# A change to a kernel

A Trainium2 kernel in Tile. Each change is traced through the code before it is run; then its result is given, and at the end why.

## The inputs

From the reference program:

~~~python
D_MODEL = 1024
BATCH = 1
SEQ = 512
DEPTH = 1
CHUNK = 64
N_MEM = 256
EPS = 1e-6
NEG_INF = -1e30
N_NORMS = 6
BRANCH_DIM = D_MODEL // 2
N_BRANCH = 3
HEAD_DIM = 64
A_Q_HEADS = BRANCH_DIM // HEAD_DIM
A_KV_HEADS = 2
A_GROUP = A_Q_HEADS // A_KV_HEADS
A_Q_DIM = A_Q_HEADS * HEAD_DIM
A_KV_DIM = A_KV_HEADS * HEAD_DIM
WINDOW = 128
WINDOW_CHUNKS = WINDOW // CHUNK
ATT_BLOCK = 128
SGU_CHUNK = 128
SGU_GROUPS = 4
SGU_DIM = BRANCH_DIM
SGU_GROUP_DIM = SGU_DIM // SGU_GROUPS
POOL_WINDOWS = (2, 4, 8, 16)
POOL_GROUPS = 4
POOL_DIM = BRANCH_DIM
POOL_GROUP_DIM = POOL_DIM // POOL_GROUPS
IN_SIZES = (A_Q_DIM, A_KV_DIM, A_KV_DIM, SGU_DIM, SGU_DIM, POOL_DIM, N_BRANCH * D_MODEL)
IN_DIM = A_Q_DIM + 2 * A_KV_DIM + 2 * SGU_DIM + POOL_DIM + N_BRANCH * D_MODEL
MEM_HEADS = 4
MEM_HEAD_DIM = 128
MEM_DIM = MEM_HEADS * MEM_HEAD_DIM
D_FF = 4 * D_MODEL
kernel_name = "hybrid_gated_parallel_streaming_trunk"
_drawn_inputs = setup_inputs
def setup_inputs(seed: int = 0) -> dict:
    key = jax.random.key(seed)
    ks = jax.random.split(key, 20)
    f32 = jnp.float32
    def dense(k, shape, fan_in):
        return jax.random.normal(k, shape, f32) * (fan_in ** -0.5)
    return {
        "x": jax.random.normal(ks[0], (BATCH, SEQ, D_MODEL), f32),
        "mem": jax.random.normal(ks[1], (BATCH, N_MEM, D_MODEL), f32),
        "g_norm": 1.0 + 0.1 * jax.random.normal(ks[2], (DEPTH, N_NORMS, D_MODEL), f32),
        "g_mem": 1.0 + 0.1 * jax.random.normal(ks[3], (DEPTH, D_MODEL), f32),
        "w_in": dense(ks[4], (DEPTH, D_MODEL, IN_DIM), D_MODEL),
        "attn_sinks": 0.5 * jax.random.normal(ks[5], (DEPTH, A_Q_HEADS), f32),
        "w_spatial": dense(ks[6], (DEPTH, SGU_GROUPS, SGU_CHUNK, SGU_CHUNK), SGU_CHUNK),
        "b_spatial": 1.0 + 0.1 * jax.random.normal(ks[7], (DEPTH, SGU_GROUPS, SGU_CHUNK), f32),
        "g_sgu": 1.0 + 0.1 * jax.random.normal(ks[8], (DEPTH, SGU_DIM), f32),
        "w_pool": dense(ks[9], (DEPTH, POOL_GROUPS, POOL_GROUP_DIM, POOL_GROUP_DIM), POOL_GROUP_DIM),
        "pool_scale": 1.0 + 0.1 * jax.random.normal(ks[10], (DEPTH, POOL_DIM), f32),
        "w_branch": dense(ks[11], (DEPTH, N_BRANCH, BRANCH_DIM, D_MODEL), BRANCH_DIM),
        "w_out": dense(ks[12], (DEPTH, D_MODEL, D_MODEL), D_MODEL),
        "w_q_mem": dense(ks[13], (DEPTH, D_MODEL, MEM_DIM), D_MODEL),
        "w_kv_mem": dense(ks[14], (DEPTH, D_MODEL, 2 * MEM_DIM), D_MODEL),
        "w_o_mem": dense(ks[15], (DEPTH, MEM_DIM, D_MODEL), MEM_DIM),
        "w_up": dense(ks[16], (DEPTH, D_MODEL, D_FF), D_MODEL),
        "w_down": dense(ks[17], (DEPTH, D_FF, D_MODEL), D_FF),
    }
def setup_inputs(seed=0):
    import zlib
    import numpy as np
    out = dict(_drawn_inputs(seed))
    spreads = {}
    factors = {'attn_sinks': 23.983}
    for name, (base, spread) in spreads.items():
        noise = np.random.default_rng([zlib.crc32(name.encode()), seed]).standard_normal(out[name].shape)
        drawn = base * np.exp(spread * noise) if base else spread * noise
        out[name] = __import__('jax').numpy.asarray(drawn.astype(out[name].dtype))
    for name, factor in factors.items():
        out[name] = (out[name] * factor).astype(out[name].dtype)
    return out
~~~

## The kernel

This version passes the check below. Parts that the changes do not touch are left out, as marked.

~~~python
import math
from contextlib import ExitStack
import numpy as np
import concourse.bass as bass
import concourse.tile as tile
from concourse import mybir
from concourse._compat import with_exitstack
F32 = mybir.dt.float32
F32R = mybir.dt.float32r
AF = mybir.ActivationFunctionType
ALU = mybir.AluOpType
AX = mybir.AxisListType
P = 128
D = 1024
S = 512
NT = S // P
KD = D // P
HALF = 256
M = 256
EPS = 1e-6
NEG = -8e30
NSLOT, NHALF, NBIG = 29, 9, 8
# ... lines 23 to 27 left out
UPK, UP0 = 4, 6
NPAIR = 4
# ... lines 30 to 35 left out
T_GATE = T_PC + 4
T_BR = T_GATE + 24
T_OUT = T_BR + 12
T_QM = T_OUT + 8
T_KM = T_QM + 4
T_VM = T_KM + 4
T_OM = T_VM + 4
T_UP = T_OM + 4
T_DN = T_UP + 32
START = (T_K, T_V, T_Q)
N_W = T_DN + 32
C_ID, C_MA, C_M0, C_RC = 0, 128, 384, 640
C_N = 656
# ... lines 49 to 55 stand in the diff
    sl = ctx.enter_context(tc.tile_pool(name="sl", bufs=1))
    pp = ctx.enter_context(tc.tile_pool(name="pp", bufs=8, space=bass.MemoryType.PSUM))
    cs = per.tile([P, C_N], F32, name="cs")
    vc = per.tile([P, V_N], F32, name="vc")
    ident = cs[:, C_ID:C_ID + P]
    ones = per.tile([P, 1], F32, name="ones")
    mhalf = per.tile([P, 4], F32, name="mhalf")
    nc.vector.memset(ones, 1.0)
    nc.vector.memset(mhalf, -0.5)
    def slot(name, dt=F32, shape=None):
        return sl.tile(shape or [P, S], dt, name=name, tag="slot", bufs=NSLOT)
    late = []
    def half(name):
        return late[0].tile([P, HALF], F32, name=name, tag="half", bufs=NHALF)
    def tiny(name):
        return sl.tile([P, 4], F32, name=name, tag=name, bufs=3)
    def pair(name, shape=None):
        return slot(name + "h", F32R, shape), slot(name + "l", F32R, shape)
    def pair_of(pool, name):
        return tuple(pool.tile([P, S], F32R, name=name + z, tag="act", bufs=2 * KD) for z in "hl")
    def bank(name="ps"):
        return pp.tile([P, 512], F32, name=name, tag="ps")
    keep = tc.keep_in_program_order
    def mm(*args, **kw):
        keep(nc.tensor.matmul(*args, **kw))
    def turn(o, i):
        keep(nc.tensor.transpose(o, i, ident))
    wdma = {}
    nparts = [0]
    def parts_of(name, shape=None):
        nparts[0] += 1
        pool, n = (late[0], NMORE) if late and nparts[0] % 4 == 0 else (wp, NRING)
        return tuple(pool.tile(shape or [P, 1024], F32R, name=f"w{c}{name}", tag=f"w{c}", bufs=n) for c in ("hi", "lo"))
    def wraw(i):
        return wp.tile([P, 1024], F32, name=f"wraw{i}", tag="wraw", bufs=2)
    def wtiles(i):
        return wraw(i), *parts_of(i)
    def wtile(i, fence=()):
        raw, hi, lo = wtiles(i)
        wdma[i] = nc.sync.dma_start(raw, wst[i]).ins
        with ExitStack() as c:
            for ins in fence:
                c.enter_context(tc.issue_after(ins))
            split(hi, lo, raw)
        return hi, lo
    def after(i, dst, src):
        with tc.issue_after(wdma[i]):
            nc.sync.dma_start(dst, src)
    def free(ins):
        return ins
    def split(hi, lo, src, order=free):
        return (order(nc.scalar.copy(hi, src)).ins,
                order(nc.vector.tensor_tensor(lo, src, hi.bitcast(F32), op=ALU.subtract)).ins)
    def split_scaled(hi, lo, src, g, order=free):
        order(nc.scalar.activation(hi, src, AF.Identity, scale=g))
        order(nc.vector.scalar_tensor_tensor(lo, src, g, hi.bitcast(F32), op0=ALU.mult, op1=ALU.subtract))
    def mm3(o, a, b, first, last):
        mm(o, lhsT=a[0], rhs=b[0], start=first, stop=False)
        mm(o, lhsT=a[0], rhs=b[1], start=False, stop=False)
        mm(o, lhsT=a[1], rhs=b[0], start=False, stop=last)
    def blk(w, j, n=P):
        return tuple(z[:, j * n:(j + 1) * n] for z in w)
    def cut(act, lo, hi):
        return tuple(z[:, lo:hi] for z in act)
    def halfcut(hf):
        return hf * HALF, (hf + 1) * HALF
    def gemm(w, act, j0, nk, ps, lo=0, hi=S):
        for k in range(nk):
            mm3(ps, blk(w, j0 + k), cut(act[k], lo, hi), k == 0, k == nk - 1)
    def sqacc(sacc, src, first, n, eng=None, order=free):
        if first:
            order(nc.scalar.activation(sacc, src, AF.Square))
        else:
            sq = half("sq") if n == HALF else slot("sq")
            order(nc.scalar.activation(sq, src, AF.Square))
            order((eng or nc.vector).tensor_tensor(sacc, sacc, sq, op=ALU.add))
    class Rstd:
        def __init__(self, sacc, n, dim=D):
            self.t = n // P
            ps = bank()
            for i in range(self.t):
                mm(ps[:, i:i + 1], lhsT=sacc[:, i * P:(i + 1) * P], rhs=ones, start=True, stop=True)
            ms, self.rs = tiny("ms"), sl.tile([P, 4], F32, name="rs", tag="rs", bufs=4)
            nc.vector.tensor_scalar(ms[:, :self.t], ps[:, :self.t], 1.0 / dim, EPS, op0=ALU.mult, op1=ALU.add)
            nc.gpsimd.tensor_tensor(self.rs[:, :self.t], ms[:, :self.t], mhalf[:, :self.t], op=ALU.pow)
        def spread(self):
            ps = bank()
            for i in range(self.t):
                mm(ps[:, i * P:(i + 1) * P], lhsT=self.rs[:, i:i + 1].broadcast_to([P, P]), rhs=ident,
                   start=True, stop=True)
            return ps[:, :self.t * P]
        def copied(self):
            n = self.t * P
            t = half("rb") if n == HALF else slot("rb")
            self.end = nc.vector.tensor_copy(t, self.spread()).ins
            return t
    with ExitStack() as c1:
        a = c1.enter_context(tc.tile_pool(name="a", bufs=1))
        def whole(name, dt=F32, shape=None):
            return a.tile(shape or [P, 4, HALF], dt, name=name, tag="s", bufs=8)
        rows2 = [a.tile([P, 2, S], F32, name=f"xr{i}", tag="wq", bufs=4) for i in range(4)]
        prob = {0: whole("s0")}
        warm, ps = slot("warm"), bank()
        nc.vector.memset(warm, 0.0)
        nc.scalar.activation(warm[:, P:2 * P], warm[:, :P], AF.Identity)
        for _ in range(WARM):
            mm(ps[:, :P], lhsT=warm[:, :P], rhs=warm[:, :P], start=True, stop=True)
        x0 = [slot(f"x0_{k}") for k in range(KD)]
        xg = [pair(f"xg{k}") for k in range(KD)]
# ... lines 165 to 190 left out
        def block(i, w=None, fence=()):
            ps = bank()
            gemm(w or wtile(i, fence), xg, 0, KD, ps)
            return ps
# ... lines 195 to 227 left out
        def products(n):
            ks = max(n - 1, 0) * P
# ... lines 230 to 238 left out
        def scores(i):
# ... lines 240 to 244 left out
            mx, ng, es, den, rd = (tiny(z) for z in ("mx", "ng", "es", "den", "rd"))
# ... lines 246 to 257 left out
        def normalised(i):
            es, den, rd = stats[i]
# ... lines 260 to 264 left out
        def turned(i):
            n, h = units[i]
            ptr[i] = tuple(whole(f"t{i}{z}", F32R, [P, 2, S]) for z in "hl")
            for kb in range(2 if n else 1):
                pt = bank()
# ... lines 270 to 272 left out
        def mixed(i):
            n, h = units[i]
            r = slice(h * 64, (h + 1) * 64)
            ks = max(n - 1, 0)
            po = bank()
# ... lines 278 to 319 left out
        for i in range(len(units) + LAG):
# ... lines 321 to 332 left out
            if i == 0:
                pt = bank()
# ... lines 335 to 358 left out
        nc.gpsimd.tensor_tensor(rsv, msv, mhalf, op=ALU.pow)
        def sub(o, p, q):
            nc.vector.tensor_tensor(o, p, q, op=ALU.subtract)
        def add(o, p, q):
            nc.vector.tensor_tensor(o, p, q, op=ALU.add)
        def mul(o, p, q):
            nc.vector.tensor_tensor(o, p, q, op=ALU.mult)
# ... lines 366 to 370 left out
        xs = {i: tuple(whole(f"x{i}{z}", F32R) for z in "hl") for i in (5, 7, 6, 3)}
        def quarters(j):
            lo, hi = rows2[j], rows2[2 + j]
# ... lines 374 to 398 left out
        wq, sg, acc, pss = {}, {}, {}, {}
        def quarter(n, ab, of="wq"):
# ... lines 401 to 411 left out
        def gready(n, i):
            if i == 1:
                src = wq[0]
            if i == 5:
                for pp in range(2):
                    add(wq[0][pp], wq[0][pp], wq[1][pp])
                src = wq[0]
            if i == 2:
                src = wq[2] = quarter(n, 2, "raw")
            if i == 6:
                src = wq[0]
            if i == 7:
                src = wq[1]
            if i == 4:
                for pp in range(2):
                    add(wq[0][pp], wq[0][pp], wq[2][pp])
                src = wq[0]
            if i == 3:
                src = quarter(n, 3, "raw")
            ws = []
# ... lines 432 to 473 left out
        def bunit(n, cc, t, ws):
            ps = bank()
            for b in range(4):
                mm3(ps, cut(ys[n][b], t * P, (t + 1) * P), cut(ws[b // 2], b % 2 * 512, b % 2 * 512 + 512), b == 0, b == 3)
            if n == 0:
                acc[t, cc] = slot(f"acc{t}{cc}")
                nc.scalar.copy(acc[t, cc], ps)
            else:
                z = sg[t, cc]
                mul(z, z, ps)
                add(acc[t, cc], acc[t, cc], z)
        def bready(n, cc):
            return [wtile(T_BR + 4 * n + 2 * cc + p) for p in range(2)]
        def spatial():
            yb = quad("ybh"), quad("ybl")
            ys[1] = each(yb)
            for g in range(4):
                ps = bank()
                for n in range(NT):
                    mm(ps[:, n * P:(n + 1) * P], lhsT=vn[n][:, g * P:(g + 1) * P], rhs=wsT[:, g, :], start=True, stop=True)
                t = slot(f"sp{g}")
                nc.vector.tensor_tensor(t.rearrange("p (n i) -> p n i", n=NT), ps.rearrange("p (n i) -> p n i", n=NT),
                                        bsp[:, g:g + 1, :].broadcast_to([P, NT, P]), op=ALU.add)
                mul(t, t, u[:, g, :])
                split(*ys[1][g], t)
        def pooled():
            ps = [bank() for _ in range(4)]
            for g in range(4):
                mm(ps[g], lhsT=wpool[:, g, :], rhs=c[:, g, :], start=True, stop=True)
            yc = quad("ych"), quad("ycl")
            ys[2] = each(yc)
            for g in range(4):
                split_scaled(*ys[2][g], ps[g], vc[:, V_PS + g:V_PS + g + 1])
        mg = []
        def merged(hf):
            if not mg:
                mg.extend(pair(f"mg{k}") for k in range(KD))
            for k in range(0, KD, 2):
                pt = bank()
                for kk2 in range(2):
                    for tb in range(2):
# ... lines 515 to 521 stand in the diff
        got = {}
        def prepare(st):
            if st == ("B", 0, 1):
                quarters(0)
                for t in range(NT):
                    nc.vector.scalar_tensor_tensor(vn[t], vn[t], rsv[:, t:t + 1], gsg, op0=ALU.mult, op1=ALU.mult)
            if st == ("S",):
                quarters(1)
                gathered(0)
            if st[0] == "B":
                return bready(*st[1:])
            if st[0] == "G":
                return gready(*st[1:])
            if st[0] == "E":
                return bready(2, st[1])
        for n in range(-2, len(steps)):
            if n + 2 < len(steps):
                got[n + 2] = prepare(steps[n + 2])
            if n < 0:
                continue
            st = steps[n]
            if st[0] == "B":
                for t in range(NT):
                    bunit(*st[1:], t, got[n])
            if st[0] == "S":
                spatial()
            if st[0] == "P":
                pooled()
            if st[0] == "G":
                gproduct(*st[1:], got[n])
        e = got[len(steps) - 2], got[len(steps) - 1]
        for t in range(NT):
            for cc in range(2):
                bunit(2, cc, t, e[cc])
# ... lines 556 to 612 stand in the diff
        mt = {}
        def fetched(k):
            mt[k] = half(f"mt{k}")
            nc.gpsimd.dma_start(mt[k], memT[k * P:(k + 1) * P, :])
        def memory(k):
            if k + 4 < KD:
                fetched(k + 4)
            split_scaled(*mx[k], mt[k], vc[:, V_GM + k:V_GM + k + 1])
# ... lines 621 to 761 stand in the diff
        rel = {}
        def relu2(ps, i, lo, hi):
            g, a, j = i // 8, i % 8 // 4, i % 4
            if (g, a) not in rel:
                rel[g, a] = f.tile([P, NPAIR, S], F32, name=f"r{g}{a}", tag="r", bufs=2)
            z = rel[g, a][:, j, lo:hi]
            nc.scalar.activation(z, ps[:, :hi - lo], AF.Relu)
            nc.scalar.activation(z, z, AF.Square)
        def whole(name):
            return f.tile([P, 1024], F32, name=name, tag="q", bufs=8)
        qs = {}
        def loads(g, *quarters):
            for ab in quarters:
                for pp in range(2):
                    i = T_DN + 8 * g + 4 * ab[0] + 2 * ab[1] + pp
                    qs[g, ab, pp] = whole(f"q{ab[0]}{ab[1]}")
# ... lines 778 to 796 stand in the diff
            relu2(ps, j, 0, HALF)
        loads(0, (0, 0), (0, 1))
# ... lines 799 to 822 stand in the diff
            relu2(ps, i, 0, S)
        acc, sums = {}, {}
        def sub(o, p, q):
            nc.vector.tensor_tensor(o, p, q, op=ALU.subtract)
        def add(o, p, q):
            nc.vector.tensor_tensor(o, p, q, op=ALU.add)
        def halves(g, a):
            return rel[g, a][:, :, :HALF], rel[g, a][:, :, HALF:]
        def parts(src, name):
            act = parts_of(f"a{name}", [P, NPAIR, HALF])
            split(*act, src)
            return act
        def ready(g, i):
            def q(ab, pp):
                return qs[g, ab, pp]
            def new(name):
                sums[g, name] = f.tile([P, NPAIR, HALF], F32, name=name, tag="s", bufs=2)
                return sums[g, name]
            def plus(ab, of):
                for pp in range(2):
                    nc.gpsimd.dma_start(q(ab, pp), wst[T_DN + 8 * g + 4 * of[0] + 2 * of[1] + pp],
                                        accum_op=ALU.add)
            a0, a1 = halves(g, 0)
            if i == 1:
                first, second = a0, (0, 0)
            if i == 7:
                first, second = new("s3"), (0, 1)
                sub(first, a0, a1)
            if i > 1 and i != 7:
                b0, b1 = halves(g, 1)
            if i == 5:
                first, second = new("s1"), (0, 0)
                sub(first, b1, a1)
            if i == 6:
                first, second = new("s2"), (0, 0)
                add(first, sums[g, "s1"], a0)
            if i == 4:
                first, second = b1, (0, 0)
            if i == 3:
                first, second = sums[g, "s2"], (1, 1)
                sub(first, first, b0)
            if i == 2:
                first, second = b0, (1, 0)
            act, ws = parts(first, i), []
            for pp in range(2):
                w = parts_of(f"b{i}")
                split(*w, q(second, pp))
                ws.append(w)
            if i in (1, 5, 6):
                plus((0, 0), {1: (0, 1), 5: (1, 1), 6: (1, 0)}[i])
            return act, ws
        def product(g, i, act, ws):
            for tb in range(2):
                ps = bank()
                for j in range(NPAIR):
                    mm3(ps, tuple(z[:, j, tb * P:(tb + 1) * P] for z in act), cut(ws[j // 2], j % 2 * 512, j % 2 * 512 + 512),
                        j == 0, j == NPAIR - 1)
                if g == 0:
                    acc[i, tb] = (slot(f"m{i}{tb}") if i not in (1, 7) else
                                  f.tile([P, S], F32, name=f"m{i}{tb}", tag="m", bufs=4))
                    nc.scalar.copy(acc[i, tb], ps)
                else:
                    add(acc[i, tb], acc[i, tb], ps)
        RESULT = {(0, 0): 2, (0, 1): 3, (1, 0): 4, (1, 1): 7}
        def combine():
            for tb in range(2):
                p = {n: acc[n, tb] for n in range(1, 8)}
                add(p[2], p[2], p[1])
# ... lines 891 to 896 left out
        xt, gy = {}, []
        def down(a, act, ws):
            for t in range(NT):
                hf, tb = divmod(t, 2)
                got, ms = [], None
                for lo, hi in ((0, 512), (512, 768), (768, 1024)) if a and t == NT - 1 else ((0, 512), (512, 1024)):
                    n, c = hi - lo, lo // 512
                    ps = bank()[:, :n]
                    for j in range(4):
                        x2 = cut(act[j], t * P, (t + 1) * P) if a else tuple(z[:, j, tb * P:(tb + 1) * P] for z in act[hf])
                        mm3(ps, x2, cut(ws[j], lo, hi), j == 0, j == 3)
                    yv = acc[RESULT[hf, c], tb][:, lo - 512 * c:hi - 512 * c]
# ... lines 909 to 915 stand in the diff
                            nc.vector.tensor_scalar_add(m2, s2, EPS)
                        else:
                            add(m2, s2, ms)
                        got.append((lo, hi, yv, yg))
                        ms = m2
# ... lines 921 to 932 stand in the diff
                steps += [("U", u - 4), ("U", u - 3), ("M", g, 1), ("U", u - 2), ("U", u - 1), ("M", g, 7)]
            steps += [("U", u), ("M", g, 5), ("U", u + 1), ("M", g, 6), ("U", u + 2), ("M", g, 4), ("U", u + 3),
                      ("M", g, 3), ("M", g, 2)]
        steps += [("C",)] + [("U", i) for i in range(28, 32)] + [("D", 0), ("D", 1)]
        def prepare(st):
            if st[0] == "U":
                return wtile(T_UP + st[1])
            if st[0] == "D":
                a = st[1]
                if a == 0:
                    gy.extend(slot(f"gy{c}") for c in range(2))
                    for c in range(2):
                        nc.sync.dma_start(gy[c], rows[0:1, 1032 + c * 512:1032 + (c + 1) * 512].broadcast_to([P, 512]))
                if a == 0:
                    act = [tuple(f.tile([P, NPAIR, HALF], F32R, name=f"e{c}", tag="q", bufs=8) for c in "hl")
                           for _ in range(2)]
                    for z, src in zip(act, halves(3, a)):
                        split(*z, src)
                else:
                    act = [pair(f"e{j}") for j in range(4)]
                    for j in range(4):
                        split(*act[j], rel[3, a][:, j, :])
                ws = [wtile(T_DN + 24 + 4 * a + j) for j in range(4)]
                if a == 0:
                    for t in range(NT):
                        xt[t] = whole(f"xt{t}")
                        nc.sync.dma_start(xt[t], xd[t * P:(t + 1) * P, :])
                return act, ws
            if st[0] == "M":
                g, i = st[1:]
                if st[1:] == (0, 1):
                    loads(0, (1, 1), (1, 0))
                got = ready(g, i)
                if i == 4 and g < 2:
                    loads(g + 1, (0, 0), (0, 1))
                if i == 2 and g < 2:
                    loads(g + 1, (1, 1), (1, 0))
                return got
        got = {}
        for n in range(-2, len(steps)):
            if n >= 0 and steps[n] == ("D", 0):
                got[n + 1] = prepare(steps[n + 1])
            if n + 2 < len(steps) and n + 2 != len(steps) - 1:
                got[n + 2] = prepare(steps[n + 2])
# ... lines 977 to 985 stand in the diff
            elif st[0] == "C":
                combine()
            else:
                down(st[1], *got.pop(n))
def _stationary(w, cols):
    k = w.shape[0] // P
    return [np.ascontiguousarray(w[:, c].reshape(k, P, P).transpose(1, 0, 2)).reshape(P, k * P) for c in cols]
def _stream(w_in, w_branch, w_out, w_q_mem, w_kv_mem, w_o_mem, w_up, w_down):
    r = np.arange
    blocks = lambda o, n: [r(o + i * P, o + (i + 1) * P) for i in range(n)]
# ... lines 996 to 1002 stand in the diff
    t += _stationary(w_in, blocks(768, 4))
    t += _stationary(w_in, blocks(1792, 4))
    for n in range(3):
        w = w_in[:, 2304 + n * D:2304 + (n + 1) * D]
        t += [two(w, 4 * a + 2 * p, c) for a in range(2) for c in range(2) for p in range(2)]
    for n in range(3):
        wb = w_branch[n]
# ... lines 1010 to 1020 stand in the diff
    return np.stack(t)
def _constants():
    c = np.zeros((P, C_N), np.float32)
    c[:, C_ID:C_ID + P] = np.eye(P)
    q = np.arange(P)[:, None] // 64
    k = np.arange(256)[None, :] // 64
    c[:, C_MA:C_MA + 256] = np.where((k <= q + 2) & (k >= q), 0.0, NEG)
    c[:, C_M0:C_M0 + 256] = np.where(k <= q, 0.0, NEG)
    c[:, C_RC:C_RC + 16] = 1.0 / (np.arange(16) + 1.0)
    return c
def kernel(**inputs):
    import concourse.bacc as bacc
    from concourse.bass_utils import run_bass_kernel_spmd
    v = {k: np.asarray(a) for k, a in inputs.items()}
    cols = lambda a: a.reshape(-1, P).T
# ... lines 1036 to 1048 stand in the diff
    nc = bacc.Bacc("TRN2", target_bir_lowering=False, num_devices=1)
    args = [nc.dram_tensor(k, a.shape, mybir.dt.from_np(a.dtype), kind="ExternalInput").ap()
            for k, a in arrays.items()]
    args.append(nc.dram_tensor("out", (S, D), F32, kind="ExternalOutput").ap())
    with tile.TileContext(nc) as tc:
        trunk(tc, *args)
    r = run_bass_kernel_spmd(nc, [arrays], core_ids=[0])
    return r.results[0]["out"][None]
~~~

## The check

Each version is built for the chip and then run in the instruction-level simulator with its race detector on. The run must end, and the outputs must be finite and agree with the reference within bounds. A version can fail by a data race, a semaphore race, a deadlock, NaN or inf, wrong values, a read of memory that it has not written, or a refusal by the build. The simulator fills memory that was never written with NaN and refuses most reads of bytes that still belong to an earlier tile. Tile gives a tile its slot at its first write; tiles of one tag take their slots in the order in which the code first writes them, while other ready work may be reordered; a deadlock over slots is found when the kernel is built.

## Change 1, to the kernel above

~~~diff
--- before.py
+++ after.py
@@ -49,7 +49,7 @@
 V_G, V_GM, V_PS = 0, 48, 56
 V_N = 60
 @with_exitstack
-def trunk(ctx: ExitStack, tc: tile.TileContext, xT, memT, wst, cst, vec, rows, wsp, wpl, out):
+def trunk(ctx: ExitStack, tc: tile.TileContext, xT, xt0, memT, wst, cst, vec, rows, wsp, wpl, out):
     nc = tc.nc
     per = ctx.enter_context(tc.tile_pool(name="per", bufs=1))
     wp = ctx.enter_context(tc.tile_pool(name="wp", bufs=1))
@@ -515,7 +515,8 @@
                         turn(pt[:, kk2 * HALF + tb * P:kk2 * HALF + (tb + 1) * P],
                              acc[2 * hf + tb, k // 4][:, (k % 4 + kk2) * P:(k % 4 + kk2 + 1) * P])
                 for kk2 in range(2):
-                    split(*cut(mg[k + kk2], *halfcut(hf)), pt[:, kk2 * HALF:(kk2 + 1) * HALF])
+                    end = split(*cut(mg[k + kk2], *halfcut(hf)), pt[:, kk2 * HALF:(kk2 + 1) * HALF])
+            return end[1]
         G = [1, 5, 2, 6, 7, 4, 3]
         steps = [("B", 0, 0), ("B", 0, 1), ("S",), ("P",)] + [("G", 0, i) for i in G] + [("G", 1, i) for i in G] + [
             ("B", 1, 0), ("B", 1, 1)] + [("G", 2, i) for i in G] + [("E", 0), ("E", 1)]
@@ -556,57 +557,37 @@
                 if (t, cc) == (2, 0):
                     merged(0)
     late.append(ctx.enter_context(tc.tile_pool(name="late", bufs=1)))
-    x = [slot(f"x{k}") for k in range(KD)]
-    for k in range(KD):
-        after(T_BR + 9, x[k], xT[k * P:(k + 1) * P, :])
+    x = {}
     def gvec(i, k):
         return vc[:, V_G + i * KD + k:V_G + i * KD + k + 1]
-    class Boundary:
-        def __init__(self, big, w0, act, nk, gi, xg):
-            self.big, self.w0, self.act, self.nk, self.gi, self.xg = big, w0, act, nk, gi, xg
-            self.ws, self.yg, self.sa, self.sb, self.r, self.rb, self.rx = ({} for _ in range(7))
-        def block(self, hf, d0, d1):
-            nk, per = self.nk, KD // self.nk
-            for d in range(d0, d1):
-                if hf == 0 and d % per == 0:
-                    self.ws[d // per] = wtile(self.w0 + d // per)
-                if d == 0:
-                    self.sa[hf] = half("sa")
-                if d % 4 == 0:
-                    self.yg[hf, d // 4] = self.big(f"yg{hf}{d}")
-            pss = {d: bank() for d in range(d0, d1)}
-            for ks in ((0, nk - 1), (nk - 1, nk)):
-                for d in range(d0, d1):
-                    for k in range(*ks):
-                        mm3(pss[d][:, :HALF], blk(self.ws[d // per], (d % per) * nk + k),
-                            cut(self.act[k], *halfcut(hf)), k == 0, k == nk - 1)
-            for d in range(d0, d1):
-                ps = pss[d][:, :HALF]
-                sqacc(self.sa[hf], ps, d == 0, HALF)
-                nc.scalar.activation(self.yg[hf, d // 4][:, d % 4, :], ps, AF.Identity, scale=gvec(self.gi, d))
-        def gemm(self, hf, d0=0, d1=KD):
-            for d in range(d0, d1, 2):
-                self.block(hf, d, d + 2)
-        def sums(self, hf):
-            self.r[hf] = Rstd(self.sa[hf], HALF)
-        def norm(self, hf, d0=0, d1=KD):
-            lo, hi = halfcut(hf)
-            if d0 == 0:
-                self.rb[hf] = self.r[hf].spread()
-                self.sb[hf] = half("sb")
-            rb = self.rb[hf]
-            for d in range(d0, d1):
-                yg, xs = self.yg[hf, d // 4][:, d % 4, :], x[d][:, lo:hi]
-                nc.vector.tensor_tensor(yg, yg, rb, op=ALU.mult)
-                nc.vector.tensor_tensor(xs, xs, yg, op=ALU.add)
-                split_scaled(*cut(self.xg[d], lo, hi), xs, gvec(self.gi + 1, d))
-                sqacc(self.sb[hf], xs, d == 0, HALF, nc.gpsimd)
-        def xsums(self, hf):
-            self.rx[hf] = Rstd(self.sb[hf], HALF)
+    def rstd(ss):
+        ms, rs = tiny("rm")[:, 0:1], tiny("rr")[:, 0:1]
+        nc.vector.scalar_tensor_tensor(ms, ss[:, 0:1], EPS, ss[:, 1:2], op0=ALU.add, op1=ALU.add)
+        nc.gpsimd.tensor_tensor(rs, ms, mhalf[:, 0:1], op=ALU.pow)
+        return rs
+    def squares(ss, c, src):
+        nc.scalar.activation(slot("sq"), src, AF.Square, scale=1.0 / 32, accum_out=ss[:, c:c + 1])
+    def residual(t, ss, yg):
+        rs = rstd(ss)
+        for c in range(2):
+            nc.vector.scalar_tensor_tensor(x[t][c], yg[c], rs, x[t][c], op0=ALU.mult, op1=ALU.add)
+        ss = tiny("sx")
+        for c in range(2):
+            squares(ss, c, x[t][c])
+        return rstd(ss)
+    def by_channel(hf, dst, gi):
+        for k in range(0, KD, 2):
+            pt = bank()
+            for j in range(2):
+                for tb in range(2):
+                    turn(pt[:, j * HALF + tb * P:j * HALF + (tb + 1) * P],
+                         x[2 * hf + tb][k // 4][:, (k % 4 + j) * P:(k % 4 + j + 1) * P])
+            for j in range(2):
+                split_scaled(*cut(dst[k + j], *halfcut(hf)), pt[:, j * HALF:(j + 1) * HALF], gvec(gi, k + j))
     with ExitStack() as c2:
         m = c2.enter_context(tc.tile_pool(name="m", bufs=1))
-        def big(name, dt=F32):
-            return m.tile([P, 4, HALF], dt, name=name, tag="big", bufs=NBIG)
+        def big(name, dt=F32, shape=None):
+            return m.tile(shape or [P, 4, HALF], dt, name=name, tag="big", bufs=NBIG)
         ssm = half("ssm")
         mh = [(big(f"mh{i}", F32R), big(f"ml{i}", F32R)) for i in range(2)]
         mx = [tuple(z[:, k % 4, :] for z in mh[k // 4]) for k in range(KD)]
@@ -621,141 +602,137 @@
             sqacc(ssm, mt[k], k == 0, M, nc.gpsimd)
         for k in range(4):
             fetched(k)
+        def grow(name, at):
+            g = big(name, F32, [P, 1024])
+            nc.sync.dma_start(g, rows[0:1, at:at + 1024].broadcast_to([P, 1024]))
+            return g
+        g1, ygs, sss, rx = grow("g1", 2056), {}, {}, {}
+        wout = {}
+        yg0 = [big(f"yg{i}", F32, [P, 2, S]) for i in range(2)]
+        def projected(c, t):
+            ps = bank()
+            for k in range(KD):
+                mm3(ps, cut(mg[k], t * P, (t + 1) * P), blk(wout[c, k // 2], k % 2, 512), k == 0, k == KD - 1)
+            if c == 0:
+                sss[t] = tiny("sy")
+            squares(sss[t], c, ps)
+            ygs[t, c] = slot("yg") if c else yg0[t // 2][:, t % 2, :]
+            mul(ygs[t, c], ps, g1[:, c * 512:(c + 1) * 512])
+            if c:
+                rx[t] = residual(t, sss[t], (ygs[t, 0], ygs[t, 1]))
         xm = [pair_of(m, f"xm{k}") for k in range(KD)]
-        first = Boundary(big, T_OUT, mg, KD, 1, xm)
-        for d in range(0, KD, 2):
-            first.gemm(0, d, d + 2)
-            if d == 0:
-                merged(1)
-            memory(d)
-            memory(d + 1)
-        first.gemm(1, 0, 2)
-        first.sums(0)
-        first.gemm(1, 2, 4)
-        first.norm(0, 0, 4)
+        for c in range(2):
+            for p in range(4):
+                wout[c, p] = wtile(T_OUT + 4 * c + p)
+            for t in range(NT):
+                projected(c, t)
+                if (c, t) == (0, 0):
+                    with tc.issue_after(merged(1)):
+                        for i in range(NT):
+                            x[i] = [slot(f"x{i}{j}") for j in range(2)]
+                            for j in range(2):
+                                nc.sync.dma_start(x[i][j], xt0[i * P:(i + 1) * P, j * 512:(j + 1) * 512])
+                memory(4 * c + t)
         rm = Rstd(ssm, M)
-        first.gemm(1, 4, 6)
-        first.norm(0, 4, 8)
-        first.gemm(1, 6, 8)
+        by_channel(0, xm, 2)
+        km = [pair(f"km{h}", [P, 2, M]) for h in range(2)]
         rbm = rm.copied()
-        qm = [pair(f"qm{h}") for h in range(4)]
-        wqm, rbx = [wtile(T_QM + h) for h in range(4)], {}
-        def qsplit(hf, h, ps):
-            t = half("qt")
-            nc.vector.tensor_tensor(t, ps[:, :HALF], rbx[hf], op=ALU.mult)
-            split(*cut(qm[h], *halfcut(hf)), t)
-        pss = [bank() for _ in range(4)]
-        for k in range(KD):
-            for h in range(4):
-                mm3(pss[h][:, :HALF], blk(wqm[h], k), cut(xm[k], 0, HALF), k == 0, k == KD - 1)
-            if k == 1:
-                first.sums(1)
-            if k == 2:
-                first.xsums(0)
-            if k == 4:
-                first.norm(1)
-        rbx[0] = first.rx[0].copied()
-        for h in range(4):
-            qsplit(0, h, pss[h])
-        km = [pair(f"km{h}", [P, 2, M]) for h in range(2)]
         def keys(h):
             ps = bank()
             gemm(wtile(T_KM + h), mx, 0, KD, ps[:, :M], 0, M)
             t = half("kt")
             nc.vector.tensor_tensor(t, ps[:, :M], rbm, op=ALU.mult)
             split(*(z[:, h % 2, :] for z in km[h // 2]), t)
+        for h in range(3):
+            keys(h)
+        by_channel(1, xm, 2)
+        keys(3)
+        sc = 1.0 / math.sqrt(128.0)
+        qm, vm, om = {}, {}, {}
+        wvm, sx, ptm = [], {}, {}
+        rsc = [per.tile([P, NT], F32, name=f"rsc{i}") for i in range(2)]
+        for t in range(NT):
+            for z, f in zip(rsc, (sc, -sc)):
+                nc.vector.tensor_scalar_mul(z[:, t:t + 1], rx[t], f)
+        def act(name, shape=None, dt=F32R):
+            return m.tile(shape or [P, S], dt, name=name, tag="act", bufs=2 * KD)
         def queries(h):
             ps = bank()
-            gemm(wqm[h], xm, 0, KD, ps[:, :HALF], HALF, S)
-            if h == 0:
-                rbx[1] = first.rx[1].copied()
-            qsplit(1, h, ps)
-        vm, wvm = [pair(f"vm{t}") for t in range(2)], []
-        pvm = {}
-        def values(t, k0, k1):
+            gemm(wtile(T_QM + h), xm, 0, KD, ps)
+            qm[h] = pair(f"qm{h}")
+            split(*qm[h], ps)
+        def mscores(t, hp):
+            sx[t, hp] = bank()
+            for j in range(2):
+                h = 2 * hp + j
+                mm3(sx[t, hp][:, j * 256:(j + 1) * 256], cut(qm[h], t * P, (t + 1) * P),
+                    tuple(z[:, j, :] for z in km[hp]), True, True)
+        def softmax(t, hp):
+            ng, den, rd = (tiny(z)[:, 0:2] for z in ("ng", "den", "rd"))
+            ps = sx[t, hp].rearrange("p (j k) -> p j k", j=2)
+            s = sx[t, hp] = act(f"sx{t}{hp}", [P, 2, M], F32) if hp else slot(f"sx{t}{hp}", F32, [P, 2, M])
+            nc.vector.tensor_reduce(ng, ps, op=ALU.max, axis=AX.X)
+            nc.vector.tensor_scalar_mul(ng, ng, rsc[1][:, t:t + 1])
+            for j in range(2):
+                nc.scalar.activation(s[:, j, :], ps[:, j, :], AF.Exp, bias=ng[:, j:j + 1], scale=rsc[0][:, t:t + 1],
+                                     accum_out=den[:, j:j + 1])
+            nc.vector.reciprocal(rd, den)
+            mul(s, s, rd.unsqueeze(2).broadcast_to([P, 2, M]))
+        def values(t):
             if not wvm:
                 wvm.extend(wtile(T_VM + i) for i in range(4))
-            if k0 == 0:
-                pvm[t] = bank()
-            for k in range(k0, k1):
-                mm3(pvm[t], cut(mx[k], t * P, (t + 1) * P), blk(wvm[k // 2], k % 2, 512), k == 0, k == KD - 1)
-            if k1 == KD:
-                split_scaled(*vm[t], pvm[t], rm.rs[:, t:t + 1])
-        sc = 1.0 / math.sqrt(128.0)
-        om = [pair(f"om{h}") for h in range(4)]
-        sx, ptm, omend = {}, {}, {}
-        def mscores(t):
-            sx[t] = [bank() for _ in range(2)]
-            for h in range(4):
-                mm3(sx[t][h // 2][:, h % 2 * 256:(h % 2 + 1) * 256], cut(qm[h], t * P, (t + 1) * P),
-                    tuple(z[:, h % 2, :] for z in km[h // 2]), True, True)
-        def softmax(t):
-            ng, den, rd = tiny("ng"), tiny("den"), tiny("rd")
-            for hp in range(2):
-                ps = sx[t][hp].rearrange("p (j k) -> p j k", j=2)
-                hs = slice(2 * hp, 2 * hp + 2)
-                s = sx[t][hp] = slot(f"sx{t}{hp}", F32, [P, 2, 256])
-                nc.vector.tensor_reduce(ng[:, hs], ps, op=ALU.max, axis=AX.X)
-                nc.vector.tensor_scalar_mul(ng[:, hs], ng[:, hs], -sc)
-                for j in range(2):
+            ps = bank()
+            for k in range(KD):
+                mm3(ps, cut(mx[k], t * P, (t + 1) * P), blk(wvm[k // 2], k % 2, 512), k == 0, k == KD - 1)
+            vm[t] = pair(f"vm{t}")
+            split_scaled(*vm[t], ps, rm.rs[:, t:t + 1])
+        def mturned(hp):
+            for j in range(2):
+                for kb in range(2):
+                    pt = bank()
+                    for t in range(NT):
+                        turn(pt[:, t * P:(t + 1) * P], sx[t, hp][:, j, kb * P:(kb + 1) * P])
                     h = 2 * hp + j
-                    nc.scalar.activation(s[:, j, :], ps[:, j, :], AF.Exp, bias=ng[:, h:h + 1], scale=sc,
-                                         accum_out=den[:, h:h + 1])
-                nc.vector.reciprocal(rd[:, hs], den[:, hs])
-                nc.vector.tensor_tensor(s, s, rd[:, hs].unsqueeze(2).broadcast_to([P, 2, 256]), op=ALU.mult)
-        def mturned(t):
-            hf, tt = divmod(t, 2)
-            if tt == 0:
-                ptm[hf] = [(big(f"pmh{hf}{kb}", F32R), big(f"pml{hf}{kb}", F32R)) for kb in range(2)]
+                    ptm[h, kb] = tuple(z(f"p{h}{kb}{i}") for i, z in enumerate([lambda n: slot(n, F32R)] * 2 if hp else [act] * 2))
+                    split(*ptm[h, kb], pt)
+        def mmixed(h):
+            po = bank()
             for kb in range(2):
-                pt = bank()
-                for h in range(4):
-                    turn(pt[:, h * P:(h + 1) * P], sx[t][h // 2][:, h % 2, kb * P:(kb + 1) * P])
-                split(*(z[:, :, tt * P:(tt + 1) * P] for z in ptm[hf][kb]), pt.rearrange("p (h i) -> p h i", h=4))
-        def mmixed(hf):
-            for h in range(4):
-                po = bank()
-                for kb in range(2):
-                    mm3(po[:, :HALF], cut(vm[kb], h * P, (h + 1) * P), tuple(z[:, h, :] for z in ptm[hf][kb]),
-                        kb == 0, kb == 1)
-                omend[hf] = split(*cut(om[h], *halfcut(hf)), po[:, :HALF])
+                mm3(po, cut(vm[kb], h * P, (h + 1) * P), ptm[h, kb], kb == 0, kb == 1)
+            om[h] = act(f"om{h}h"), act(f"om{h}l")
+            split(*om[h], po)
+        for hp in range(2):
+            for h in (2 * hp, 2 * hp + 1):
+                queries(h)
+            for t in range(NT):
+                mscores(t, hp)
+            for t in range(NT):
+                softmax(t, hp)
+        values(0)
+        mturned(0)
+        values(1)
+        for h in range(2):
+            mmixed(h)
+        mturned(1)
+        for h in range(2, 4):
+            mmixed(h)
+        g3, rx3 = grow("g3", 3080), {}
         xf = [pair(f"xf{k}") for k in range(KD)]
-        second = Boundary(big, T_OM, om, 4, 3, xf)
-        for h in range(4):
-            keys(h)
-            if h == 2:
-                first.xsums(1)
-        queries(0)
-        queries(1)
-        mscores(0)
-        softmax(0)
-        queries(2)
-        queries(3)
-        mscores(1)
-        softmax(1)
-        values(0, 0, 8)
-        mturned(0)
-        values(1, 0, 4)
-        mturned(1)
-        values(1, 4, 8)
-        mscores(2)
-        mmixed(0)
-        softmax(2)
-        mscores(3)
-        softmax(3)
-        second.gemm(0, 0, 4)
-        mturned(2)
-        second.gemm(0, 4, 6)
-        mturned(3)
-        second.gemm(0, 6, 8)
-        mmixed(1)
-        second.sums(0)
-        second.gemm(1, 0, 2)
-        second.norm(0, 0, 1)
-        for d in range(2, KD, 2):
-            second.gemm(1, d, d + 2)
-            second.norm(0, d - 1, d + 1)
-        second.norm(0, 7, 8)
+        wom = [wtile(T_OM + i) for i in range(4)]
+        omend = {}
+        for t in range(NT):
+            ss, ps, yg = tiny("sy"), [bank() for _ in range(2)], big(f"yo{t}", F32, [P, 2, S])
+            for hs in ((0, 3), (3, 4)):
+                for c in range(2):
+                    for h in range(*hs):
+                        mm3(ps[c], cut(om[h], t * P, (t + 1) * P), blk(wom[2 * c + h // 2], h % 2, 512), h == 0, h == 3)
+            for c in range(2):
+                squares(ss, c, ps[c])
+                omend[t] = nc.vector.tensor_tensor(yg[:, c, :], ps[c], g3[:, c * 512:(c + 1) * 512], op=ALU.mult).ins
+            rx3[t] = residual(t, ss, (yg[:, 0, :], yg[:, 1, :]))
+            if t == 2:
+                pass
+        by_channel(0, xf, 4)
     with ExitStack() as c3:
         f = c3.enter_context(tc.tile_pool(name="f", bufs=1))
         dr = c3.enter_context(tc.tile_pool(name="dr", bufs=1, space=bass.MemoryType.DRAM))
@@ -778,19 +755,14 @@
                     wdma[i] = nc.sync.dma_start(qs[g, ab, pp], wst[i]).ins
                     if ab == (0, 1):
                         nc.gpsimd.dma_start(qs[g, ab, pp], wst[i + 4], accum_op=ALU.add)
-        wup = [wtile(T_UP + i, omend[0 if i < 2 else 1]) for i in range(UP0)]
+        wup = [wtile(T_UP + i) for i in range(UP0)]
         pss = [bank() for _ in range(UPK)]
         for k in range(KD):
             for j in range(UPK):
                 mm3(pss[j][:, :HALF], blk(wup[j], k), cut(xf[k], 0, HALF), k == 0, k == KD - 1)
-            if k == 2:
-                second.sums(1)
-            if k == 3:
-                second.xsums(0)
-            if k == 4:
-                second.norm(1)
         for i in range(UPK):
             relu2(pss[i], i, 0, HALF)
+        by_channel(1, xf, 4)
         for j in range(UPK, UP0):
             ps = bank()
             gemm(wup[j], xf, 0, KD, ps[:, :HALF], 0, HALF)
@@ -799,24 +771,15 @@
         for j in range(UP0):
             ps = bank()
             gemm(wup[j], xf, 0, KD, ps[:, :HALF], HALF, S)
-            if j == 0:
-                second.xsums(1)
             relu2(ps, j, HALF, S)
-        rq = [per.tile([P, 4], F32, name=f"rq{hf}") for hf in range(2)]
-        rq32 = [per.tile([P, 4], F32, name=f"rqs{hf}") for hf in range(2)]
-        for hf in range(2):
-            r = second.rx[hf].rs[:, :2]
-            nc.vector.tensor_tensor(rq[hf][:, :2], r, r, op=ALU.mult)
-            nc.vector.tensor_scalar_mul(rq32[hf][:, :2], rq[hf][:, :2], 1.0 / 32)
         xd = dr.tile([S, D], F32, name="xd")
-        def xturned(t):
-            xs = whole(f"xs{t}")
+        for t in range(NT):
             for c in range(2):
-                pt = bank()
-                for j in range(4):
-                    turn(pt[:, j * P:(j + 1) * P], x[4 * c + j][:, t * P:(t + 1) * P])
-                nc.scalar.copy(xs[:, c * 512:(c + 1) * 512], pt)
-            nc.sync.dma_start(xd[t * P:(t + 1) * P, :], xs)
+                nc.sync.dma_start(xd[t * P:(t + 1) * P, c * 512:(c + 1) * 512], x[t][c])
+        rq, rq32 = (per.tile([P, NT], F32, name=z) for z in ("rq", "rq32"))
+        for t in range(NT):
+            nc.vector.tensor_tensor(rq[:, t:t + 1], rx3[t], rx3[t], op=ALU.mult)
+        nc.vector.tensor_scalar_mul(rq32, rq, 1.0 / 32)
         def up(i, w):
             ps = bank()
             gemm(w, xf, 0, KD, ps)
@@ -909,7 +872,7 @@
                     add(yv, yv, ps)
                     if a:
                         s2, m2 = tiny("s2")[:, 0:1], tiny("m2")[:, 0:1]
-                        nc.scalar.activation(slot("sq")[:, :n], yv, AF.Square, scale=rq32[hf][:, tb:tb + 1], accum_out=s2)
+                        nc.scalar.activation(slot("sq")[:, :n], yv, AF.Square, scale=rq32[:, t:t + 1], accum_out=s2)
                         yg = slot("yg")[:, :n]
                         nc.vector.tensor_tensor(yg, yv, gy[c][:, lo - 512 * c:hi - 512 * c], op=ALU.mult)
                         if ms is None:
@@ -921,12 +884,12 @@
                 if a:
                     rs, rr = tiny("rst")[:, 0:1], tiny("rr")[:, 0:1]
                     nc.gpsimd.tensor_tensor(rs, ms, mhalf[:, 0:1], op=ALU.pow)
-                    nc.vector.tensor_tensor(rr, rs, rq[hf][:, tb:tb + 1], op=ALU.mult)
+                    nc.vector.tensor_tensor(rr, rs, rq[:, t:t + 1], op=ALU.mult)
                     for lo, hi, yv, yg in got:
                         nc.vector.scalar_tensor_tensor(yv, yg, rr, xt[t][:, lo:hi], op0=ALU.mult, op1=ALU.add)
                         if hi % 512 == 0:
                             nc.sync.dma_start(out[t * P:(t + 1) * P, hi - 512:hi], acc[RESULT[hf, hi // 512 - 1], tb])
-        steps = [("X", 0), ("X", 1), ("U", 6), ("M", 0, 1), ("X", 2), ("U", 7), ("X", 3), ("M", 0, 7)]
+        steps = [("U", 6), ("M", 0, 1), ("U", 7), ("M", 0, 7)]
         for g in range(3):
             u = 8 * g + 8
             if g:
@@ -977,9 +940,7 @@
             if n < 0:
                 continue
             st = steps[n]
-            if st[0] == "X":
-                xturned(st[1])
-            elif st[0] == "U":
+            if st[0] == "U":
                 up(st[1], got.pop(n))
             elif st[0] == "M":
                 product(st[1], st[2], *got.pop(n))
@@ -996,7 +957,6 @@
     heads = [np.concatenate([r(b * 64, b * 64 + 64), r((4 + b) * 64, (4 + b) * 64 + 64)]) for b in range(4)]
     moving = lambda w: [np.ascontiguousarray(w[2 * i * P:2 * (i + 1) * P].reshape(2, P, 512).transpose(1, 0, 2))
                         .reshape(P, 1024) for i in range(4)]
-    pairs = lambda t: [np.concatenate(t[i:i + 2], axis=1) for i in range(0, len(t), 2)]
     two = lambda w, k, c: np.concatenate([w[(k + j) * P:(k + j + 1) * P, c * 512:(c + 1) * 512] for j in range(2)], axis=1)
     t = _stationary(w_in, heads + blocks(512, 2))
     t += moving(w_in[:, 1280:1792])
@@ -1010,11 +970,11 @@
         if n == 0:
             wb = wb[np.concatenate(heads)]
         t += [two(wb, 2 * p, c) for c in range(2) for p in range(2)]
-    t += _stationary(w_out, blocks(0, 8))
+    t += [two(w_out, 2 * p, c) for c in range(2) for p in range(4)]
     t += _stationary(w_q_mem, blocks(0, 4))
     t += _stationary(w_kv_mem, blocks(0, 4))
     t += moving(w_kv_mem[:, 512:])
-    t += pairs(_stationary(w_o_mem, blocks(0, 8)))
+    t += [two(w_o_mem, 2 * p, c) for c in range(2) for p in range(2)]
     t += _stationary(w_up, blocks(0, 32))
     t += [two(w_down, 8 * g + 4 * a + 2 * p, c) for g in range(3) for a in range(2) for c in range(2) for p in range(2)]
     t += [w_down[i * P:(i + 1) * P] for i in range(24, 32)]
@@ -1036,13 +996,14 @@
     w = {k: v[k][0] for k in ("w_in", "w_branch", "w_out", "w_q_mem", "w_kv_mem", "w_o_mem", "w_up", "w_down")}
     arrays = {
         "xT": np.ascontiguousarray(v["x"][0].T),
+        "xt0": np.ascontiguousarray(v["x"][0]),
         "memT": np.ascontiguousarray(v["mem"][0].T),
         "wst": _stream(**w),
         "cst": _constants(),
         "vec": np.ascontiguousarray(np.concatenate(
             [cols(v["g_norm"][0]), cols(v["g_mem"][0]), cols(v["pool_scale"][0])], axis=1)),
         "rows": np.concatenate([v["attn_sinks"][0], v["b_spatial"][0].reshape(-1), v["g_sgu"][0],
-                                v["g_norm"][0, 5]])[None, :],
+                                v["g_norm"][0, 5], v["g_norm"][0, 1], v["g_norm"][0, 3]])[None, :],
         "wsp": np.ascontiguousarray(v["w_spatial"][0].transpose(2, 0, 1)),
         "wpl": np.ascontiguousarray(v["w_pool"][0].transpose(1, 0, 2)),
     }
~~~

### Trace

1. The diff, hunk by hunk.
- Signature: new DRAM input `xt0`, shape [512, 1024].
- `merged` returns the last VectorE instruction of `split`.
- `Boundary` is removed. `x` becomes token-major. New are `rstd` (tags `rm`, `rr`), `squares` (tag `slot`, `accum_out`), `residual` (tag `sx`) and `by_channel` (tag `ps`).
- `big` takes a shape.
- New `grow`, `yg0` (tag `big`) and `projected` (tags `sy`, `slot`, `ps`); `x` loads; `rsc` in `per`; attention per head pair (tags `act`, `slot`); output projection with `yo` and `sy`.
- The `wup` fence and the `second.*` calls are dropped; `by_channel(1, xf, 4)` is added.
- `xd` is stored straight from `x`; `rq` and `rq32` become [P, 4].
- `rq32` and `rq` are indexed by `t`; the "X" steps are removed.
- Host: `pairs` is dropped, `w_out` and `w_o_mem` use `two`, `rows` grows by 2048.

2. Host layout. `rows` holds 8 + 512 + 512 = 1032 values before gain 5, matching the existing offset 1032. Gain 1 starts at 2056 and gain 3 at 3080, ending at 4104, as `grow` uses. `w_out` gives 2 × 4 = 8 tiles (`T_QM = T_OUT + 8`). Tile 4c + p holds row blocks 2p and 2p+1, read as `blk(wout[c, k // 2], k % 2, 512)`. `w_o_mem` gives 4 tiles, index 2c + h // 2. `xt0` is second in both the dictionary and the signature. All indices agree.

3. Operands and first writers. `squares` is a ScalarE activation from PSUM or SBUF with an fp32 accumulator output. With scale 1/32 each column sums to (sum of squares)/1024, and `rstd` adds both columns and EPS. `mul(ygs, ps, g1...)` has one PSUM input. The GpSimd `pow` reads `ms` and `mhalf`, both SBUF. `ss[:, 0:1]` and `ss[:, 1:2]` are written by `squares` with c = 0 and c = 1 before `rstd` in code order. `x[t][c]` is loaded at (c, t) = (0, 0), and first read at (1, 0). No printed operand is illegal or unwritten.

4. `merged(1)` and `issue_after`. `projected(0, 0)` reads `mg` columns 0:128, from `merged(0)`. Trip (0, 2) reads 256:384, written by `merged(1)`, which is traced after (0, 0). The block issues SyncE DMAs while the named instruction is on VectorE, so it adds no edge; the loads still wait for slots of tag `slot`. Count: 16 `mg`, 4 `acc` still awaiting `merged(1)`, 8 `x`, 1 `sq` = 29 = NSLOT. `merged(1)` frees the four `acc` tiles without taking a new slot. Other holders from the first phase are in lines left out.

5. Tag `sy`. `tiny` is `sl.tile([P, 4], F32, name=name, tag=name, bufs=3)`: three slots. `projected` has `if c == 0: sss[t] = tiny("sy")`, then `squares(sss[t], c, ps)`, and the loop has `c` outside and `t` inside.
- (0, 0): `sss[0]` takes slot 1.
- (0, 1): `sss[1]` takes slot 2.
- (0, 2): `sss[2]` takes slot 3.
- (0, 3): `sss[3]` needs a fourth slot at its first write, the `accum_out` of that `squares`.
What releases one? `sss[0]` is written again by `squares(sss[0], 1, ps)` at (1, 0) and read by `rstd(ss)` in `residual`. `sss[1]` and `sss[2]` are last touched at (1, 1) and (1, 2). So the activation of (0, 3) must follow at least the activation of (1, 0).

6. Can reordering supply that? The matmuls of (1, 0) can proceed: they need a bank, `mg` and `wout[1, *]`, none tied to `sy`. The activation of (1, 0) is `nc.scalar.activation(slot("sq"), src, AF.Square, ..., accum_out=...)`. Its main output is a fresh tile of tag `slot`, first written by that instruction. The activation of (0, 3) likewise first-writes its own `sq` tile of tag `slot`, earlier in the code. Tiles of one tag are first written in code order, so the `sq` of (1, 0) comes after the `sq` of (0, 3). The cycle:
- activation (0, 3) needs a `sy` slot;
- a `sy` slot needs the release of `sss[0]`, `sss[1]` or `sss[2]`;
- each release needs activation (1, 0), (1, 1) or (1, 2);
- each of those follows activation (0, 3) through tag `slot`.
No free `slot` count or engine order breaks it. This is a deadlock over slots on every schedule.

7. Tag `rr`, three slots. Each `residual` takes two: a short-lived `rs` and the returned one. `rx[0..3]` are read by `tensor_scalar_mul(z[:, t:t + 1], rx[t], f)` far later in the code. Those instructions write `rsc0` and `rsc1`, tiles with their own tags, and depend only on `rx[t]`, so they may move up and release the slot. `rx3[t]` is read by the `rq[:, t:t + 1]` products, with the same freedom. Unlike step 6, no shared tag pins these readers behind the blocked writer.

8. Tag `big`, 8 slots, each 4 KiB per partition for [P, 4, 256], [P, 1024] and [P, 2, 512] alike. Four `mh` tiles, `g1` and two `yg0` make 7; `g3` is the eighth; `yo0..3` reuse slots freed after `residual` and `values(1)`. The tag does not grow.

9. Tag `act`, 16 slots, all held by `xm` until `queries(3)`. The first later writer is `sx[t, 1]` in `softmax(t, 1)`, which follows `queries(3)` by data. Then 4 `sx`, 8 `ptm` for heads 0 and 1, and `om` 0 and 1 make 16. `om[2]` needs freed slots: `ptm` 0 and 1 are released by `mmixed(0)` and `mmixed(1)`, earlier on TensorE. Banks: four score banks and one query bank stay within 8.

10. Values. Queries are left unnormalised; `rsc[0]` = rx·sc is positive per token partition, so the maximum of the raw scores times `rsc[1]` is the right bias. `by_channel` uses gains 2 and 4, the former `gi + 1`. `rq[:, t]` replaces `rq[hf][:, tb]` with t = 2·hf + tb. In the second projection one `sy` tile is written twice and read within a single trip, so three slots suffice there.

11. Removed blocks. The `omend` fence was an ordering edge only; data and slot dependencies on `wup` remain. The `xd` stores read `x[t][c]` after the second `residual` and are traced before the `xt` loads from the same DRAM tile.

12. Weighing. Steps 2 to 4 and 7 to 11 show no refusal, race or wrong value in the printed lines. Steps 5 and 6 show four `sy` tiles alive across the `c` loop with three slots, and the only releasing instructions ordered behind the blocked one. That fault is certain and is met at scheduling, before any simulation. The forecast is a deadlock over slots, found when the kernel is built.

Verdict before the run: it deadlocks (chance of passing: 5 in 100).

### Result

The version deadlocked.

~~~text
DeadlockException: Deadlock detected!
Tile sy_3041 (needed by I-3043, InstActivation from kernel.py::569) is waiting for a slot of tag 'sy' (without tag= or offset=, a tile's tag is its name) of pool 'sl' (bufs=3); all of that tag's slots are held by sy_2883, sy_2969, sy_3005.
Tile wraw72_3798 (needed by I-3801, InstDMACopy from kernel.py::95) is waiting for a slot of tag 'wraw' of pool 'wp' (bufs=2); all of that tag's slots are held by wraw70_3786, wraw71_3792.
Tile whi70_3787 (needed by I-3790, InstTensorCopy from kernel.py::107) is waiting for a slot of tag 'whi' of pool 'wp' (bufs=6); all of that tag's slots are held by whi62_3512, whi63_3547, whi64_3650, whi66_3326, whi67_3361, whi68_3396.
If the tiles on a line above must be live at the same time, raise bufs= for their tag or give some of them another tag.
  line 1014, in kernel: with tile.TileContext(nc) as tc:
~~~

## Trying a fix

Steps 5 and 6 found this fault. `sy_3041` is `sss[3]`, needed by `I-3043`, the `squares` activation of (0, 3); `sy_2883`, `sy_2969` and `sy_3005` are `sss[0]` to `sss[2]`. The `wraw72` line is a later weight load and the `whi70` line the copy in a later weight `split`, both queued behind it.

~~~diff
--- before.py
+++ after.py
@@ -609,4 +609,5 @@
         g1, ygs, sss, rx = grow("g1", 2056), {}, {}, {}
         wout = {}
+        ssy = sl.tile([P, 2 * NT], F32, name="ssy")
         yg0 = [big(f"yg{i}", F32, [P, 2, S]) for i in range(2)]
         def projected(c, t):
@@ -615,5 +616,5 @@
                 mm3(ps, cut(mg[k], t * P, (t + 1) * P), blk(wout[c, k // 2], k % 2, 512), k == 0, k == KD - 1)
             if c == 0:
-                sss[t] = tiny("sy")
+                sss[t] = ssy[:, 2 * t:2 * t + 2]
             squares(sss[t], c, ps)
             ygs[t, c] = slot("yg") if c else yg0[t // 2][:, t % 2, :]
~~~

One tile now holds all four pairs of sums in disjoint columns, so (0, 3) waits for no release, and `sy` serves only the second projection, one tile per trip. It costs 32 bytes per partition; the free space is not printed. Tag `rr` is the next risk: `rx[0]` to `rx[2]` fill its three slots until the `rsc` products move up, which nothing printed prevents. Left-out holders of `slot` could still hide a fault. Chance of passing: 80 in 100.

The patched version passed the check.

The run confirms that storage for all four pairs of sums removes the deadlock, and that three `rr` slots and the left-out holders of `slot` stop nothing; the patched version was not run on a chip. The patch cures the fault, adds no wait that the sums do not need, and gives up 32 bytes per partition. `tiny("sy")` could instead have taken four slots.

## Why change 1 failed

The check's rules decide the case: a tile takes its slot at its first write, and tiles of one tag are first written in code order. A tag then needs as many slots as tiles that must be alive together. Before the change the printed `tiny` tiles of this phase, such as those in `softmax` and `Rstd`, were finished within their call or a few calls, and the sums of squares lay in `half` tiles, so none was held open across such a loop.

On a chip. The build stops while the instructions are being ordered, so no program exists and nothing reaches a chip.

The trace in hindsight. The forecast of the trace was right. Steps 5 and 6 decided it, and both hold: four `sy` tiles against three slots, with the releasing activations pinned behind the blocked one through tag `slot`. Step 4 rested on left-out lines for other holders of `slot`, and step 7 on the scheduler moving the readers of `rx[t]` and `rx3[t]` forward. The patched version leaves both tags as they were and passes, so neither hid a second fault.

To carry over. When a loop nest is reordered so that a tile opened in the first outer trip is finished in the second, count the tiles of its tag alive at the turn of the outer loop against `bufs`. Then check whether the releasing instruction must come after the blocked one: for example by data, by a kept program order, or, as here, because both first-write tiles of one tag.
